# A change to a kernel

A Trainium2 kernel in raw Bass. Each change is traced through the code before it is run; then its result is given, and at the end why.

## The inputs

From the reference program:

~~~python
D_MODEL = 2048
BATCH = 1
SEQ = 256
DEPTH = 1
CHUNK = 64
HG_HEADS = 8
HG_DK = 128
HG_DV = 128
HG_WIDTH = HG_HEADS * HG_DV
AT_HEADS = 16
AT_DH = 64
AT_WIDTH = AT_HEADS * AT_DH
LEFT_CHUNKS = 8
BAND = (LEFT_CHUNKS + 1) * CHUNK
REL_CLIP = 256
N_REL = 2 * REL_CLIP + 1
D_FF = 4 * D_MODEL
N_BRANCH = 2
EPS = 1e-6
D_IN = 4 * HG_WIDTH + 3 * AT_WIDTH + N_BRANCH * D_MODEL
SPLIT_POINTS = (HG_WIDTH, 2 * HG_WIDTH, 3 * HG_WIDTH, 4 * HG_WIDTH,
                4 * HG_WIDTH + AT_WIDTH, 4 * HG_WIDTH + 2 * AT_WIDTH, 4 * HG_WIDTH + 3 * AT_WIDTH)
GRID_W = 64
GM_GROUPS = 8
GM_HEAD = 128
GM_WIDTH = GM_GROUPS * GM_HEAD
CHUNK_2 = 128
NA_HEADS = 16
NA_HEAD_DIM = 64
NA_WIDTH = NA_HEADS * NA_HEAD_DIM
NA_KR = 8
NA_KC = 16
IN_COLS = 2 * GM_WIDTH + 3 * NA_WIDTH + N_BRANCH * D_MODEL
D_FF_2 = 5504
CONV_W = 3
RMS_EPS = 1e-6
LN_EPS = 1e-5
NEG_INF = -1e30
_drawn_inputs = setup_inputs
def setup_inputs(seed=0):
    out = dict(first_inputs(seed))
    for name, value in second_inputs(seed + 1).items():
        if name != "x":
            out[name + "_2"] = value
    return out
def setup_inputs(seed=0):
    import zlib
    import numpy as np
    out = dict(_drawn_inputs(seed))
    spreads = {}
    factors = {'hg_norm_w': 6.794,
     'rel_bias': 5.947,
     'norm_mix_w': 4.459,
     'gm_ln_b_2': 8.0,
     'conv_b_2': 8.0,
     'norm_mlp_w': 8.0}
    for name, (base, spread) in spreads.items():
        noise = np.random.default_rng([zlib.crc32(name.encode()), seed]).standard_normal(out[name].shape)
        drawn = base * np.exp(spread * noise) if base else spread * noise
        out[name] = __import__('jax').numpy.asarray(drawn.astype(out[name].dtype))
    for name, factor in factors.items():
        out[name] = (out[name] * factor).astype(out[name].dtype)
    return out
~~~

## The kernel

This version passes the check below. Parts that the changes do not touch are left out, as marked.

~~~python
from contextlib import ExitStack
import concourse.bass as bass
import numpy as np
from concourse import mybir
F32 = mybir.dt.float32
F32R = mybir.dt.float32r
BF16 = mybir.dt.bfloat16
ALU = mybir.AluOpType
ACT = mybir.ActivationFunctionType
AX_X = mybir.AxisListType.X
ds = bass.ds
P = 128
T = 256
NT = T // P
D = 2048
KD = D // P
HEADS = 8
WIDTH = HEADS * P
FF1 = 4 * D // P
FF2 = 5504 // P
N_REL = 513
RPB_R, RPB_C = 15, 31
# ... lines 23 to 27 left out
NREL_COLS = 384
RPB_BACK = RPB_R * RPB_C - 1 - (10 * RPB_C + 63 + 15)
SLOTS = 5
LEAD = 4
RAW = 4
KB = 8
CHUNK = 512
OUT_ACT = 3 * D // 8
BLOCK = KB * P
class Phase:
    def __init__(self, name, before, iters, blocks, tiles, crosses, shapes=None):
        self.name, self.iters, self.blocks, self.tiles, self.crosses = name, iters, blocks, tiles, crosses
# ... lines 40 to 48 left out
    def block(self, i, b):
        return self.base + self.blocks * i + b
    def tile(self, i, t):
        return self.tbase + self.tiles * i + t
    def cross(self, i, c):
        return self.cbase + self.crosses * i + c
    def slot(self, i, b):
        return self.block(i, b) % SLOTS
    def landed(self, i, b):
        return (self.block(i, b) // SLOTS + 1) * 16
    def size(self, b):
        kt, cols = self.shapes.get(b, (KB, P))
        return kt * cols
    def source(self, i, b):
        return self.start + self.words * i + P * sum(self.size(c) for c in range(b))
class Step:
    def __init__(self, kind, group, t, value=0, half=0):
        self.kind, self.group, self.t, self.value, self.half = kind, group, t, value, half
# ... lines 67 to 79 stand in the diff
        "ffn1last": downs(FF1 // KB - 1),
        "ffn2first": [s for t in range(FF2 % KB) for s in up_steps(-1, t, 2)] + mixed_steps(0, 2, tail),
        "ffn2": mixed_steps(1, 2, downs(0)) + mixed_steps(2, 2, downs(1), 2),
        "ffn2last": downs(FF2 // KB - 1),
    }
# ... lines 85 to 101 stand in the diff
    for name, iters, blocks, tiles, crosses, shapes in plan:
        before = out[name] = Phase(name, before, iters, blocks, tiles, crosses, shapes)
    return out
# ... lines 105 to 114 left out
):
    ph = phases()
    last_phase = ph["ffn2last"]
    with ExitStack() as ctx:
        def sb(name, shape, dt=F32):
            return ctx.enter_context(nc.sbuf_tensor(name, shape, dt))
        def psum(name):
            return ctx.enter_context(nc.psum_tensor(name, [P, 512], F32))
        def sem(name):
            return ctx.enter_context(nc.semaphore(name))
        w_raw = [sb(f"w_raw{s}", [P, BLOCK]) for s in range(SLOTS)]
        w_hi = [sb(f"w_hi{s}", [P, BLOCK], F32R) for s in range(SLOTS)]
        w_lo = [sb(f"w_lo{s}", [P, BLOCK], F32R) for s in range(SLOTS)]
        hT = sb("hT", [P, KD, T])
        XU = sb("XU", [P, KD, 2 * T], F32R)
        XY = sb("XY", [P, KD, 2 * T], F32R)
        G = sb("G", [P, 2 * KD, T])
        Gf = G[:, :, :].rearrange("p a t -> p (a t)")
        U = G[:, 0:KD, :]
        squares = G[:, KD:2 * KD, :]
        sums = sb("sums", [P, 9, P], F32R)
        masks = sb("masks", [P, 9, P], BF16)
        ident = sb("ident", [P, P])
        ones = sb("ones", [P, P])
        cols = sb("cols", [P, P])
        convc = sb("convc", [P, 4, 2 * FF2])
        small = sb("small", [P, 64])
# ... lines 142 to 146 left out
        sqacc = sb("sqacc", [P, 2, T])
        sqb = sb("sqb", [P, 2, T])
        lg_hi = sb("lg_hi", [P, NT, P], F32R)
        lg_lo = sb("lg_lo", [P, NT, P], F32R)
        AT = sb("AT", [P, 3, P])
# ... lines 152 to 154 left out
        probs = sb("probs", [P, NT, 2, T])
        pT = sb("pT", [P, 4, P])
        bias = sb("bias", [P, 2, NREL_COLS])
        soft = sb("soft", [P, 4, 2, 2])
        acc = [psum("acc0"), psum("acc1")]
        acc_first = psum("acc_first")
        psE, psA, psT, psS, psX = (psum(n) for n in ("psE", "psA", "psT", "psS", "psX"))
        C_MIX1, C_MLP1, C_FIN1, C_MIX2, C_FFN2, C_FIN2, C_LB, C_LNG, C_LNB = 0, 16, 32, 48, 64, 80, 96, 112, 120
        eps_rms, eps_ln, hgw = small[:, 0:1], small[:, 1:2], small[:, 2:3]
# ... lines 164 to 166 left out
        tok_r1, tok_ln, tok_ms, tok_rs = (small[:, 40 + 2 * n:42 + 2 * n] for n in range(4))
        val_sum, val_mean, val_sq, val_rs = small[:, 48:52], small[:, 52:54], small[:, 54:56], small[:, 56:58]
        val_banks = [[acc[0], acc[1]], [psA, psE]]
        gain, shift = Gf[:, 0:WIDTH], Gf[:, WIDTH:2 * WIDTH]
# ... lines 171 to 178 left out
        def head2_bank(i, t):
            return acc[(7 * i + t) % 2]
        def values(a):
            return Gf[:, 24 * T + a * WIDTH:24 * T + (a + 1) * WIDTH]
# ... lines 183 to 191 stand in the diff
            j, half = divmod(b, 2)
            return i * 16 + (4 * (j // 2) + 2 * half + j % 2)
        def mixed_before(b, blocks):
            return [b // 2 - 1] if b and b % 2 == 0 else [b // 2] if b == blocks - 1 else []
# ... lines 196 to 199 left out
        def ring_half(group, n):
            return group % 2 * KB + n
        landed = [sem(f"landed{s}") for s in range(SLOTS)]
        hi_done, lo_ready, w_used = sem("hi_done"), sem("lo_ready"), sem("w_used")
        acc_free, cross_ready = sem("acc_free"), sem("cross_ready")
# ... lines 205 to 211 left out
        stat_done, rs_ready = sem("stat_done"), sem("rs_ready")
        names = {}
        def S(name):
            if name not in names:
                names[name] = sem(name)
            return names[name]
        TILE_CREDIT = 2
        block = ctx.enter_context(nc.Block())
        @block.sync
        def _(sp):
# ... lines 222 to 230 left out
            def load_x(q):
                sp.dma_start(hT[:, 2 * q:2 * q + 2, :], x_t[:, 2 * q:2 * q + 2, :]).then_inc(x_in[q], 16)
            def side(name, i, b):
                if name == "heads1" and b == 4:
                    offset = i * (2 * N_REL) + 1
                    sp.wait_ge(S("scores_read1"), i * 2)
                    sp.dma_start(bias[:, :, :], bass.AP(tensor=rel_bias.tensor, offset=offset,
                                                        ap=[[1, P], [N_REL, 2], [1, NREL_COLS]])).then_inc(S("bias1_in"), 16)
                if name == "ffn1last" and b == 0:
                    sp.dma_start(HS[:, 0:2, :, :].rearrange("p a b c -> p (a b c)"), w_s_t).then_inc(S("ws_in"), 16)
                    sp.dma_start(HS[:, 2:4, :, :].rearrange("p a b c -> p (a b c)"),
                                 bass.AP(tensor=mix_bias.tensor, offset=0, ap=[[0, P], [1, WIDTH]])).then_inc(S("bs_in"), 16)
                    sp.dma_start(kTop[:, 0:64], window).then_inc(S("bs_in"), 16)
# ... lines 244 to 249 stand in the diff
                    for r in range(2):
                        for h in range(2):
                            sp.dma_start(
                                bias[64 * r:64 * r + 64, h, :].rearrange("p (j k) -> p j k", k=64),
                                bass.AP(tensor=rpb_back.tensor,
                                        offset=offset + (h * RPB_R * RPB_C + r * RPB_C),
                                        ap=[[1, 64], [RPB_C, 6], [1, 64]])).then_inc(S("bias2_in"), 16)
            load_x(0)
            for name, p in ph.items():
                for i in range(p.iters):
                    for b in range(p.blocks):
                        load(name, p, i, b)
                        side(name, i, b)
                        if name == "vals1" and b < 5:
# ... lines 264 to 282 stand in the diff
                                            start=first and k == 0, stop=last and k == nk - 1 and k % 2 == 1,
                                            skip_group_check=True)
# ... lines 285 to 291 stand in the diff
                        high(k)
                        done = low(k)
# ... lines 294 to 301 stand in the diff
                hi = w_hi[s][:, :].rearrange("p (k n) -> p k n", k=2)
                lo = w_lo[s][:, :].rearrange("p (k n) -> p k n", k=2)
                pe.wait_ge(lo_ready, p.block(0, b) - RAW + 1)
                for k in range(2):
                    pe.wait_ge(*ready(k0 + k))
                    for a in range(NT):
                        bank, first, last = banks[a], k0 + k == 0, k0 + k == KD - 1
                        x_hi, x_lo = (X[:, k0 + k, T * n + a * P:T * n + (a + 1) * P] for n in range(2))
                        nc.tensor.matmul(bank[:, :], x_hi, hi[:, k, :], start=first, stop=False, skip_group_check=True)
                        nc.tensor.matmul(bank[:, :], x_hi, lo[:, k, :], start=False, stop=False, skip_group_check=True)
                        done = nc.tensor.matmul(bank[:, :], x_lo, hi[:, k, :], start=False, stop=last, skip_group_check=True)
                done.then_inc(w_used, 1)
# ... lines 314 to 327 left out
            def one_by_one(s, base):
                return lambda k: (s, base + k + 1)
# ... lines 330 to 462 left out
            def branches(name):
                p = ph[name]
                X = XY if name == "branch1" else XU
                x = name[-1]
                for i in range(p.iters):
                    for b in range(p.blocks):
# ... lines 469 to 478 stand in the diff
                for i in range(p.iters):
                    for b in range(p.blocks):
                        if b % 2 == 0:
                            bank_free(p, i, b // 2)
                        products(p, i, b, acc[b // 2 % 2], X, KB * (b % 2), b % 2 == 0, b % 2 == 1,
                                 operand=one_by_one(S(f"m_ready{name[-1]}"), 0) if b < 2 else None)
# ... lines 485 to 499 stand in the diff
                            rms_sum()
                        tile += s.half
                        continue
                    nk = FF2 % KB if s.group < 0 else KB
# ... lines 504 to 516 stand in the diff
            ffn("ffn1last", 0, XY, XU, S("act1_ready"))
            p = ph["gmv"]
            pe.wait_ge(acc_free, ph["ffn1last"].tile(0, KD - 3) + 1 + TILE_CREDIT)
            for b in range(p.blocks):
                c = b // (KD // 2)
                if b in (KD, 3 * KD // 2):
                    pe.wait_ge(S("gv_ready"), NT * (c - 1))
# ... lines 524 to 532 left out
            def mix(i):
# ... lines 534 to 537 left out
                for n in range(2 * NT):
                    h, a = i + n // NT, n % NT
                    done = nc.tensor.matmul(psA[:, n * P:(n + 1) * P], values(a)[:, h * P:(h + 1) * P],
                                            HS[:, 0:2, :, :].rearrange("p a b c -> p (a b c)")[:, ds(h * P, P)],
                                            start=True, stop=True)
                done.then_inc(S("mix_full"), 1)
# ... lines 544 to 549 left out
            }
            p = ph["heads2"]
            for i in range(p.iters):
# ... lines 553 to 576 stand in the diff
            act.dma_start(cols[:, :], columns).then_inc(v_in, 16)
            act.dma_start(ident[:, :], identity).then_inc(c_in, 16)
            act.preload_act_table_set("natural_log_exp_and_others")
            def round_block(p, i, b):
# ... lines 581 to 585 left out
                if p.block(i, c) >= RAW + SLOTS:
                    act.wait_ge(w_used, p.block(i, c) - SLOTS + 1)
                act.activation(w_hi[s][:, 0:n], w_raw[s][:, 0:n], ACT.Copy).then_inc(hi_done, 1)
            def copy_cross(p, i, c, b, bank):
                act.wait_ge(w_used, p.block(i, b) + 1)
                act.activation(cross[:, p.cross(i, c) % 2, :], bank[:, T:2 * T], ACT.Copy).then_inc(cross_ready, 1)
# ... lines 592 to 669 left out
            def high_of_attention(x, i, X):
                act.wait_ge(S(f"attended{x}"), i + 1)
                act.activation(X[:, ds(i + HEADS, 1), 0:T], psS[:, 0:T].rearrange("p (a t) -> p a t", a=1),
                               ACT.Copy).then_inc(S(f"ybh_ready{x}"), 1)
            for i in range(p.iters):
                for b in range(p.blocks):
# ... lines 676 to 696 left out
                    if b in (6, 8, 10, 12):
# ... lines 698 to 702 left out
                        act.activation(HS[:, 0, :, :], psE[:, :], ACT.Exp).then_inc(S("decay_exp"), 1)
# ... lines 704 to 708 left out
                    if b == 14:
                        act.wait_ge(S("top_full"), i + 1)
                        act.activation(AT[:, 1, :], psE[:, T:T + P], ACT.Copy).then_inc(S("top_copied"), 1)
                        round_next(p, i, b)
                    if b == 16:
                        act.wait_ge(S("o_full"), i + 1)
                        act.activation(wk(0), psE[:, 0:T], ACT.Copy).then_inc(S("o_copied"), 1)
# ... lines 716 to 728 stand in the diff
                p, x = ph[name], name[-1]
                act.wait_ge(S(f"gates_z{x}"), HEADS)
                for i in range(p.iters):
# ... lines 732 to 757 left out
            act.wait_ge(stat_done, 2)
            rstd(rs[:, :], psS[:, 0:T], D, eps_rms, rs1[:, :], rs_ready)
            def next_operand(p, j):
# ... lines 761 to 763 left out
                act.activation(sqb[:, 1, :], hT[:, j, :], ACT.Square,
                               scale=cols[:, C_FIN1 + j:C_FIN1 + j + 1]).then_inc(sq2_ready, 1)
            def ffn1(name, i):
                p, tile, c = ph[name], 0, 0
                for b, s in enumerate(FFN[name]):
# ... lines 769 to 775 stand in the diff
                        c += 1
                    if name == "ffn1last" and b:
                        next_operand(p, b - 1)
                    tile += s.half if s.kind == "up" else 1
# ... lines 780 to 784 left out
            def norms_one():
                act.wait_ge(stat_done, 3)
                link(act.activation(rs[:, :], psS[:, 0:T], ACT.Ln, bias=eps_rms, scale=1.0 / D))
                act.activation(rs1[:, :], rs[:, :], ACT.Exp, scale=-0.5).then_inc(S("rs1_ready"), 1)
# ... lines 789 to 835 left out
            for i in range(p.iters):
                for b in range(p.blocks):
# ... lines 838 to 844 left out
                    if b == 6:
                        act.wait_ge(S("ya_z2"), i + 1)
                        act.activation(XU[:, ds(i, 1), 0:T], work[:, 1:2, 0:T], ACT.Copy).then_inc(S("yah_ready2"), 1)
# ... lines 848 to 855 left out
                    if b == 13:
                        high_of_attention(2, i, XU)
            branches("branch2", XY)
# ... lines 859 to 873 stand in the diff
                if u.value == 0:
                    act.wait_ge(S("gate_conv"), n + 1)
                    act.activation(wk(4), wk(2), ACT.Silu).then_inc(S("gate_silu"), 1)
                else:
                    act.wait_ge(S("act2_z"), n + 1)
                    act.activation(XY[:, ring_half(u.group, u.t), 0:T], wk(5), ACT.Copy).then_inc(S("act2_hi"), 1)
            def ffn2(name, i, late):
                p, tile, c = ph[name], 0, 0
                for b, s in enumerate(FFN[name]):
                    round_block(p, i, b)
                    conv_late(*late)
                    late = (None, 0)
                    if b and complete(FFN[name][b - 1]):
# ... lines 887 to 889 left out
                        ch = n + u.value * FF2
                        act.activation(wk(2 + u.value), work[:, u.value, 0:T], ACT.Identity, scale=convc[:, 0, ds(ch, 1)],
                                       bias=convc[:, 3, ds(ch, 1)]).then_inc(S("conv_first"), 1)
# ... lines 893 to 915 stand in the diff
                act.wait_ge(S("out_scaled1"), c + 1)
                act.dma_start(out[0, P:2 * P, c * OUT_ACT:(c + 1) * OUT_ACT], part).then_inc(S("out_done"), 16)
        @block.gpsimd
        def _(pool):
            def add_square(n):
                pool.wait_ge(sq_ready, n + 1)
                nc.gpsimd.tensor_tensor(sqacc[:, 0, :], sqacc[:, 0, :], sqb[:, 0, :], ALU.add).then_inc(sq_added, 1)
                pool.wait_ge(sq_added, n + 1)
            def clear_sums():
                nc.gpsimd.memset(sqacc[:, :, :], 0.0).then_inc(S("sums_cleared"), 1)
                cleared[0] += 1
                pool.wait_ge(S("sums_cleared"), cleared[0])
            cleared = [0]
            nc.gpsimd.memset(ones[:, :], 1.0).then_inc(S("ones_set"), 1)
# ... lines 930 to 948 left out
            pool.wait_ge(stat_done, 1)
            clear_sums()
            out_projection("out1", 0)
            pool.wait_ge(stat_done, 2)
            clear_sums()
            p = ph["ffn1last"]
            for b in range(p.blocks):
                add_square(KD + b)
                pool.wait_ge(sq2_ready, b + 1)
                nc.gpsimd.tensor_tensor(sqacc[:, 1, :], sqacc[:, 1, :], sqb[:, 1, :], ALU.add).then_inc(sq2_added, 1)
                pool.wait_ge(sq2_added, b + 1)
# ... lines 960 to 972 stand in the diff
            V = nc.vector
            def mark(ins, s, value):
                ins.then_inc(s, 1)
                dve.wait_ge(s, value)
            def low_part(p, i, b):
# ... lines 978 to 981 left out
                dve.wait_ge(hi_done, p.block(i, c) - RAW + 1)
                V.tensor_tensor(w_lo[s][:, 0:n], w_raw[s][:, 0:n], w_hi[s][:, 0:n].bitcast(F32),
                                ALU.subtract).then_inc(lo_ready, 1)
            def tile_sum(p, i, c, b, t, bank, dst):
                dve.wait_ge(cross_ready, p.cross(i, c) + 1)
                mark(V.tensor_tensor(dst, bank[:, 0:T], cross[:, p.cross(i, c) % 2, :], ALU.add), acc_free,
                     p.tile(i, t) + 1 + TILE_CREDIT)
# ... lines 989 to 1047 left out
            def low_of_attention(x, i, X):
                dve.wait_ge(S(f"ybh_ready{x}"), i + 1)
                mark(V.tensor_tensor(X[:, ds(i + HEADS, 1), T:2 * T], psS[:, 0:T].rearrange("p (a t) -> p a t", a=1),
                                     X[:, ds(i + HEADS, 1), 0:T].bitcast(F32), ALU.subtract), S(f"yb_ready{x}"), i + 1)
# ... lines 1052 to 1063 left out
            for i in range(p.iters):
                for b in range(p.blocks):
# ... lines 1066 to 1104 left out
                    if b in (8, 10, 12, 14):
# ... lines 1106 to 1113 left out
                        if h:
                            ins = V.tensor_tensor(AT[:, 2 * a, :], AT[:, 2 * a, :], wk(8)[:, 0:P], ALU.add)
# ... lines 1116 to 1128 left out
                    if b in (11, 13, 15, 17):
                        n = (b - 11) // 2
                        tile_sum(p, i, 5 + n, b, 5 + n, bank, wk(8))
                        ins = V.tensor_tensor(G[:, ds(i * 4 + n, 1), :], work[:, 8:9, 0:T],
# ... lines 1133 to 1137 left out
                    if b == 12:
                        softmax_back(0, P, 1, i)
                    if b == 16:
# ... lines 1141 to 1153 stand in the diff
                    for b in range(p.blocks):
                        low_part(p, i, b)
                        j, half = divmod(b, 2)
# ... lines 1157 to 1169 left out
            def add_to_residual(p, i, b, t, bank, j):
                dve.wait_ge(w_used, p.block(i, b) + 1)
                h = hT[:, ds(j, 1), :]
                link(V.tensor_tensor(h, bank[:, 0:T].rearrange("p (a t) -> p a t", a=1), h, ALU.add))
                mark(V.tensor_tensor(h, bank[:, T:2 * T].rearrange("p (a t) -> p a t", a=1), h, ALU.add), acc_free,
                     p.tile(i, t) + 1 + TILE_CREDIT)
# ... lines 1176 to 1190 left out
            out_projection("out1", XY, 0, C_MLP1)
            dve.wait_ge(rs_ready, 2)
            def ffn1(name, i):
# ... lines 1194 to 1200 stand in the diff
                        n, at = made(name, i, s.group) + s.t, ring_half(s.group, s.t)
                        mark(V.scalar_tensor_tensor(wk(1), wk(0), 0.0, wk(0), ALU.max, ALU.mult), S("act1_z"), n + 1)
                        dve.wait_ge(S("act1_hi"), n + 1)
# ... lines 1204 to 1210 left out
                    tile += s.half if s.kind == "up" else 1
# ... lines 1212 to 1257 left out
            for i in range(p.iters):
                for b in range(p.blocks):
# ... lines 1260 to 1286 left out
                    if b in (7, 9, 11, 13):
                        n = (b - 7) // 2
                        tile_sum(p, i, 3 + n, b, 3 + n, bank, wk(8))
                        ins = V.tensor_tensor(G[:, ds(i * 4 + n, 1), :], work[:, 8:9, 0:T],
# ... lines 1291 to 1312 left out
            def ffn2(name, i, late):
                p, tile, c = ph[name], 0, 0
                for b, s in enumerate(FFN[name]):
                    low_part(p, i, b)
                    if late is not None:
                        low_product(*late)
                        late = None
                    if b and complete(FFN[name][b - 1]):
# ... lines 1321 to 1326 left out
                        ins = V.scalar_tensor_tensor(y, work[:, u.value, 2:T + 2], convc[:, 2, ds(ch, 1)], y, ALU.mult, ALU.add)
                        if u.value == 0:
                            mark(ins, S("gate_conv"), n + 1)
                        else:
                            link(ins)
                            dve.wait_ge(S("gate_silu"), n + 1)
                            mark(V.tensor_tensor(wk(5), wk(4), y, ALU.mult), S("act2_z"), n + 1)
# ... lines 1334 to 1367 stand in the diff
    half = b % 2
    if name == "heads1":
        t = b // 2
        starts = [1, 0, 3, 5, 4]
        col = starts[t] * WIDTH + i * P if t < 5 else (7 * WIDTH + (t - 5) // 2 * D + (t - 5) % 2 * P + i * (2 * P))
# ... lines 1373 to 1376 left out
    if name == "heads2":
        t = b // 2
        starts = [0, 3, 2]
        col = starts[t] * WIDTH + i * P if t < 3 else (5 * WIDTH + (t - 3) // 2 * D + (t - 3) % 2 * P + i * (2 * P))
# ... lines 1381 to 1389 left out
    step = FFN[name][b]
    if name.startswith("ffn1"):
        first = (i * 2 + step.group) * BLOCK
        if step.kind == "up":
            return part(a["w_up"][0], step.half * BLOCK, KB, first + step.t * P)
        return part(a["w_down"][0], first, KB, step.t * P)
# ... lines 1396 to 1404 stand in the diff
def shape_constants():
    t = np.arange(P)
    s_, t_ = t[:, None], t[None, :]
    sums = np.zeros((9, P, P), np.float32)
    masks = np.zeros((9, P, P), np.float32)
    sums[0] = s_ > t_
    sums[8] = s_ <= t_
# ... lines 1412 to 1425 left out
def columns_of(a):
    def cols(v):
# ... lines 1428 to 1433 left out
def kernel(**inputs):
    import concourse.bacc as bacc
    from concourse.bass_utils import run_bass_kernel_spmd
    nc = bacc.Bacc("TRN2", target_bir_lowering=False, num_devices=1, dynamic_dma_scratch_size=1024)
    a = {n: np.asarray(v) for n, v in inputs.items()}
    columns, constants = columns_of(a), shape_constants()
# ... lines 1440 to 1446 stand in the diff
    args.append(nc.dram_tensor("out_dram", (1, T, D), F32, kind="ExternalOutput").ap())
    two_blocks(nc, *args)
    r = run_bass_kernel_spmd(nc, [arrays], core_ids=[0])
    return r.results[0]["out_dram"]
~~~

## The check

Each version is built for the chip and then run in the instruction-level simulator with its race detector on. The run must end, and the outputs must be finite and agree with the reference within bounds. A version can fail by a data race, a semaphore race, a deadlock, NaN or inf, wrong values, a read of memory that it has not written, or a refusal by the build. The simulator fills memory that was never written with NaN and refuses most reads of bytes that still belong to an earlier tile.

## Change 1, to the kernel above

~~~diff
--- before.py
+++ after.py
@@ -67,13 +67,14 @@
 def up_steps(group, t, values):
     return [Step("up", group, t, value, half) for value in range(values) for half in range(2)]
 def mixed_steps(group, values, down, late=0):
-    share = len(down) // KB
+    share = -(-len(down) // KB)
+    late = max(late, KB * share - len(down))
     ends = [max(0, (t + 1) * share - late) for t in range(KB - 1)] + [len(down)]
     return [s for t in range(KB) for s in up_steps(group, t, values) + down[ends[t - 1] if t else 0:ends[t]]]
 def ffn_steps():
     def downs(group):
         return [Step("down", group, j) for j in range(KD)]
-    tail = [Step("down", -1, j) for j in range(0, KD, 2)]
+    tail = [Step("down", -1, j) for j in range(FF2 % KB * (D // CHUNK) // 2)]
     return {
         "ffn1first": [s for t in range(KB) for s in up_steps(0, t, 1)] + mixed_steps(1, 1, downs(0)),
         "ffn1": mixed_steps(2, 1, downs(1)) + mixed_steps(3, 1, downs(2)),
@@ -85,17 +86,21 @@
 FFN = ffn_steps()
 def ffn_counts(name):
     ups = sum(s.kind == "up" and s.half == 1 for s in FFN[name])
-    downs = sum((2 if s.group < 0 else 1) for s in FFN[name] if s.kind == "down")
+    downs = sum(s.kind == "down" for s in FFN[name]) if name.startswith("ffn1") else 0
     return len(FFN[name]), ups + downs, ups
+def down_units(step):
+    nk = FF2 % KB if step.group < 0 else KB
+    return [(u // nk, u % nk, nk) for u in (2 * step.t, 2 * step.t + 1)]
+def chunk_number(name, i, group, c):
+    return (0 if group < 0 else i * 2 + group + 1) * (D // CHUNK) + c
 def phases():
-    tail = {b: (FF2 % KB, 2 * P) for b, s in enumerate(FFN["ffn2first"]) if s.kind == "down"}
     plan = [("vals1", 1, 32, 0, 0, None), ("heads1", HEADS, 18, 9, 9, None), ("branch1", 2, 16, 16, 16, None), ("out1", 2, 16, 8, 0, None),
             ("ffn1first", 1, *ffn_counts("ffn1first"), None),
             ("ffn1", FF1 // KB // 2 - 1, *ffn_counts("ffn1"), None),
             ("ffn1last", 1, *ffn_counts("ffn1last"), None),
             ("gmv", 1, 32, 0, 0, None), ("heads2", HEADS, 14, 7, 7, None),
             ("branch2", 2, 16, 16, 16, None), ("out2", 2, 16, 8, 0, None),
-            ("ffn2first", 1, *ffn_counts("ffn2first"), tail),
+            ("ffn2first", 1, *ffn_counts("ffn2first"), None),
             ("ffn2", FF2 // KB // 2, *ffn_counts("ffn2"), None),
             ("ffn2last", 1, *ffn_counts("ffn2last"), None)]
     out, before = {}, None
@@ -183,9 +188,18 @@
         def wk(n):
             return work[:, n, 0:T]
         four_banks = [acc[0], acc[1], psT, psX]
-        def ffn_bank(name, t):
-            shift = -ffn_counts(name)[1] % 4 if name.endswith("first") else 0
+        def ffn_bank(p, i, t):
+            if p.name.startswith("ffn2"):
+                return up_banks[(p.tile(i, t) - ph["ffn2first"].tbase) % 3]
+            shift = -ffn_counts(p.name)[1] % 4 if p.name.endswith("first") else 0
             return four_banks[(t + shift) % 4]
+        up_banks = [acc[0], acc[1], acc_first]
+        down_banks = [[psT, psX], [psE, psA]]
+        final_row = Gf[:, NT * D:(NT + 1) * D]
+        final_last = Gf[:, (NT + 1) * D:(NT + 1) * D + NT * CHUNK]
+        square_sums = small[:, 48:56]
+        def token_part(a, c):
+            return Gf[:, a * D + c * CHUNK:a * D + (c + 1) * CHUNK]
         def complete(step):
             return step.kind == "up" and step.half == 1
         def gate_of(i, b):
@@ -244,6 +258,9 @@
                     sp.wait_ge(S("mz_ready1"), KD)
                     sp.dma_start(Gf[:, 0:2 * WIDTH],
                                  bass.AP(tensor=norm_rows.tensor, offset=0, ap=[[0, P], [1, 2 * WIDTH]])).then_inc(S("bs_in"), 16)
+                if name == "ffn2first" and b == 0:
+                    sp.wait_ge(S("mz_ready2"), KD)
+                    sp.dma_start(final_row, bass.AP(tensor=norm_rows.tensor, offset=2 * WIDTH, ap=[[0, P], [1, D]])).then_inc(S("bs_in"), 16)
                 if name == "heads2" and b == 4:
                     offset = i * (2 * RPB_R * RPB_C) + RPB_BACK
                     sp.wait_ge(S("scores_read2"), i * 2)
@@ -264,19 +281,20 @@
                             for q in ((1,), (2,), (3,), (4, 5), (6, 7))[b]:
                                 load_x(q)
             for c in range(2):
-                sp.wait_ge(S("out_scaled0"), c + 1)
+                sp.wait_ge(S("out_scaled0"), 2 * c + 1)
                 sp.dma_start(out[0, 0:P, c * D // 2:(c + 1) * D // 2], Gf[:, c * D // 2:(c + 1) * D // 2])\
                   .then_inc(S("out_done"), 16)
-            sp.wait_ge(S("out_scaled0"), 3)
+            sp.wait_ge(S("out_scaled0"), 4)
             sp.dma_start(out[0, P:2 * P, 2 * OUT_ACT:D], Gf[:, D + 2 * OUT_ACT:2 * D]).then_inc(S("out_done"), 16)
             sp.wait_ge(S("out_done"), 16 * 5)
         @block.tensor
         def _(pe):
-            def products(p, i, b, bank, X, k0, first, last, nk=KB, col=0, width=P, operand=None):
+            def products(p, i, b, bank, X, k0, first, last, nk=KB, col=0, width=P, operand=None, ks=None, used=1):
                 s = p.slot(i, b)
                 hi = w_hi[s][:, 0:nk * width].rearrange("p (k n) -> p k n", k=nk)
                 lo = w_lo[s][:, 0:nk * width].rearrange("p (k n) -> p k n", k=nk)
-                if col == 0:
+                ks = range(nk) if ks is None else ks
+                if col == 0 and ks[0] == 0:
                     pe.wait_ge(lo_ready, p.block(i, b) - RAW + 1)
                 def high(k):
                     return nc.tensor.matmul(bank[:, :], hi[:, k, col:col + P], X[:, k0 + k, :],
@@ -285,7 +303,7 @@
                 def low(k):
                     return nc.tensor.matmul(bank[:, 0:T], lo[:, k, col:col + P], X[:, k0 + k, 0:T],
                                             start=False, stop=last and k == nk - 1 and k % 2 == 0, skip_group_check=True)
-                for k in range(nk):
+                for k in ks:
                     if operand is not None:
                         pe.wait_ge(*operand(k0 + k))
                     if k % 2 == 0:
@@ -294,8 +312,8 @@
                     else:
                         low(k)
                         done = high(k)
-                if col + P == width:
-                    done.then_inc(w_used, 1)
+                if col + P == width and used:
+                    done.then_inc(w_used, used)
             def value_products(p, b, X, banks, ready):
                 c, k0 = b // (KD // 2), 2 * (b % (KD // 2))
                 s = p.slot(0, b)
@@ -469,10 +487,16 @@
                         pe.wait_ge(acc_free, p.tile(i, b) - 3 + TILE_CREDIT)
                         if b < 2:
                             pe.wait_ge(acc_free, p.tbase - 1 + b + TILE_CREDIT)
-                        if b == 1:
+                        if i + b == 0:
+                            pe.wait_ge(S(f"ya_ready{x}"), HEADS - 1)
+                            products(p, i, b, four_banks[0], X, 0, True, True, ks=range(KB - 1), used=0)
+                        elif i == 0 and b == 1:
                             pe.wait_ge(S(f"yb_ready{x}"), HEADS)
-                        products(p, i, b, four_banks[b % 4], X, KB * (b % 2), True, True,
-                                 operand=one_by_one(S(f"ya_ready{x}"), 0) if b == 0 else None)
+                            products(p, i, b, four_banks[1], X, KB, True, True, used=0)
+                            pe.wait_ge(S(f"ya_ready{x}"), HEADS)
+                            products(p, i, 0, four_banks[0], X, 0, True, True, ks=(KB - 1,), used=2)
+                        else:
+                            products(p, i, b, four_banks[b % 4], X, KB * (b % 2), True, True)
             def out_projection(name):
                 p = ph[name]
                 X = XU if name == "out1" else XY
@@ -485,15 +509,16 @@
             branches("branch1")
             out_projection("out1")
             def ffn_bank_free(p, i, t):
-                back = 1 if p.name.endswith("first") and t < 4 else 3
+                two = p.name.startswith("ffn2")
+                back = 1 if p.name.endswith("first") and t < (2 if two else 4) else 2 if two else 3
                 pe.wait_ge(acc_free, p.tile(i, t) - back + TILE_CREDIT)
-            def ffn(name, i, X, A, ready, finish=None, operand=None, sums=0):
+            def ffn(name, i, X, A, ready, operand=None, sums=0):
                 p, tile, waited = ph[name], 0, set()
                 for b, s in enumerate(FFN[name]):
                     if s.kind == "up":
                         if s.half == 0:
                             ffn_bank_free(p, i, tile)
-                        products(p, i, b, ffn_bank(name, tile), X, KB * s.half, s.half == 0, s.half == 1,
+                        products(p, i, b, ffn_bank(p, i, tile), X, KB * s.half, s.half == 0, s.half == 1,
                                  operand=operand if b < 2 else None)
                         if sums and b == 1:
                             pe.wait_ge(sq_added, sums)
@@ -504,13 +529,32 @@
                     if s.group not in waited:
                         pe.wait_ge(ready, made(name, i, s.group) + nk)
                         waited.add(s.group)
-                    for c in range(2 if s.group < 0 else 1):
+                    if name.startswith("ffn2"):
+                        token_downs(p, i, b, s, A)
+                    else:
                         ffn_bank_free(p, i, tile)
-                        products(p, i, b, ffn_bank(name, tile), A, ring_half(s.group, 0), True, True, nk,
-                                 c * P, 2 * P if s.group < 0 else P)
+                        products(p, i, b, ffn_bank(p, i, tile), A, ring_half(s.group, 0), True, True)
                         tile += 1
-                    if finish is not None and s.t >= 2:
-                        finish(s.t - 2)
+            def token_downs(p, i, b, s, A):
+                slot = p.slot(i, b)
+                hi = w_hi[slot][:, :].rearrange("p (k n) -> p k n", k=2)
+                lo = w_lo[slot][:, :].rearrange("p (k n) -> p k n", k=2)
+                pe.wait_ge(lo_ready, p.block(i, b) - RAW + 1)
+                for e, (c, k, nk) in enumerate(down_units(s)):
+                    g = chunk_number(p.name, i, s.group, c)
+                    if k == 0 and g >= 2:
+                        pe.wait_ge(S("chunk_out"), NT * (g - 1))
+                    for a in range(NT):
+                        bank = down_banks[g % 2][a]
+                        if k == 0 and s.group < 0:
+                            for j in range(4):
+                                nc.tensor.matmul(bank[:, j * P:(j + 1) * P], hT[:, 4 * c + j, a * P:(a + 1) * P], ident[:, :],
+                                                 start=j == 0, stop=False, skip_group_check=True)
+                        x_hi, x_lo = (A[:, ring_half(s.group, k), T * n + a * P:T * n + (a + 1) * P] for n in range(2))
+                        nc.tensor.matmul(bank[:, :], x_hi, hi[:, e, :], start=k == 0 and s.group >= 0, stop=False, skip_group_check=True)
+                        nc.tensor.matmul(bank[:, :], x_hi, lo[:, e, :], start=False, stop=False, skip_group_check=True)
+                        done = nc.tensor.matmul(bank[:, :], x_lo, hi[:, e, :], start=False, stop=k == nk - 1, skip_group_check=True)
+                done.then_inc(w_used, 1)
             ffn("ffn1first", 0, XY, XU, S("act1_ready"), operand=one_by_one(x_ready, 0), sums=KD)
             for i in range(ph["ffn1"].iters):
                 ffn("ffn1", i, XY, XU, S("act1_ready"))
@@ -553,24 +597,10 @@
                 in_tiles(p, i, XY, after2, lambda t: head2_bank(i, t))
             branches("branch2")
             out_projection("out2")
-            def output_transposes(j):
-                pe.wait_ge(S("hw_ready"), j + 1)
-                bank = (psE, psA)[j % 2]
-                if j >= 2:
-                    pe.wait_ge(S("out_copied"), j - 1)
-                for a in range(NT):
-                    done = nc.tensor.transpose(bank[:, a * P:(a + 1) * P], sqb[:, j % 2, a * P:(a + 1) * P], ident[:, :])
-                done.then_inc(S("outT_full"), 1)
             ffn("ffn2first", 0, XU, XY, S("act2_ready"), operand=one_by_one(x_ready, 2 * KD), sums=3 * KD)
             for i in range(ph["ffn2"].iters):
                 ffn("ffn2", i, XU, XY, S("act2_ready"))
-            ffn("ffn2last", 0, XU, XY, S("act2_ready"), output_transposes)
-            output_transposes(KD - 2)
-            output_transposes(KD - 1)
-            pe.wait_ge(S("sqf_added"), KD)
-            for a in range(NT):
-                done = nc.tensor.matmul(psT[:, a:a + 1], sqacc[:, 0, a * P:(a + 1) * P], ones[:, 0:1], start=True, stop=True)
-            done.then_inc(S("out_sum"), 1)
+            ffn("ffn2last", 0, XU, XY, S("act2_ready"))
         @block.scalar
         def _(act):
             link = Link(act, act_step)
@@ -716,13 +746,15 @@
                         evac_pT(0, 1, i)
                         evac_pT(1, 1, i)
                         round_next(p, i, b)
+                        if i == HEADS - 1:
+                            act.preload_act_table_set("natural_log_exp_and_others")
                     if b == 17:
+                        high_of_attention(1, i, XY)
                         act.wait_ge(S("o_sum"), i + 1)
                         link(act.activation(wk(5), psE[:, 0:T], ACT.Ln, bias=eps_rms, scale=1.0 / P))
                         act.activation(wk(5), wk(5), ACT.Exp, scale=-0.5).then_inc(S("o_rstd"), 1)
                         act.wait_ge(S("ya_z1"), i + 1)
                         act.activation(XY[:, ds(i, 1), 0:T], work[:, 0:1, 0:T], ACT.Copy).then_inc(S("yah_ready1"), 1)
-                        high_of_attention(1, i, XY)
             def free_cross(p, i, t):
                 act.wait_ge(acc_free, p.tile(i, t) - 1 + TILE_CREDIT)
             def branches(name, X):
@@ -769,7 +801,7 @@
                     round_block(p, i, b)
                     if s.kind == "up" and s.half:
                         free_cross(p, i, tile)
-                        copy_cross(p, i, c, b, ffn_bank(name, tile))
+                        copy_cross(p, i, c, b, ffn_bank(p, i, tile))
                         n = made(name, i, s.group) + s.t
                         act.wait_ge(S("act1_z"), n + 1)
                         act.activation(XU[:, ring_half(s.group, s.t), 0:T], wk(1), ACT.Copy).then_inc(S("act1_hi"), 1)
@@ -859,15 +891,14 @@
             out_projection("out2", XU, 2, C_FFN2)
             act.wait_ge(stat_done, 5)
             rstd(rs[:, :], psS[:, 0:T], D, eps_rms, rs1[:, :], rs_ready)
-            def final_tile(p, j):
-                act.wait_ge(acc_free, p.tile(0, j) + 1 + TILE_CREDIT)
-                if j >= 2:
-                    act.wait_ge(S("sqf_added"), j - 1)
-                act.activation(wk(6 + j % 2), hT[:, j, :], ACT.Square).then_inc(S("sqf_ready"), 1)
-                if j >= 2:
-                    act.wait_ge(S("outT_full"), j - 1)
-                act.activation(sqb[:, j % 2, :], hT[:, j, :], ACT.Copy,
-                               scale=cols[:, C_FIN2 + j:C_FIN2 + j + 1]).then_inc(S("hw_ready"), 1)
+            def final_squares(c):
+                g = chunk_number("ffn2last", 0, FF2 // KB - 1, c)
+                for a in range(NT):
+                    act.wait_ge(S("chunk_out"), NT * g + a + 1)
+                    if NT * c + a >= 2:
+                        act.wait_ge(S("sqf_added"), NT * c + a - 1)
+                    act.activation(probs[:, a, :, :].rearrange("p b c -> p (b c)"), token_part(a, c), ACT.Square,
+                                   accum_out=square_sums[:, 4 * a + c:4 * a + c + 1]).then_inc(S("sqf_added"), 1)
             def conv_late(u, n):
                 if u is None:
                     return
@@ -893,23 +924,23 @@
                         late = (u, n)
                     if complete(s):
                         free_cross(p, i, tile)
-                        copy_cross(p, i, c, b, ffn_bank(name, tile))
+                        copy_cross(p, i, c, b, ffn_bank(p, i, tile))
                         c += 1
-                    if name == "ffn2last" and b:
-                        final_tile(p, b - 1)
-                    tile += s.half if s.kind == "up" else (2 if s.group < 0 else 1)
+                    if name == "ffn2last" and b and b % 4 == 0:
+                        final_squares(b // 4 - 1)
+                    tile += s.half if s.kind == "up" else 0
                 return late
             late = ffn2("ffn2first", 0, (None, 0))
             for i in range(ph["ffn2"].iters):
                 late = ffn2("ffn2", i, late)
             act.preload_act_table_set("natural_log_exp_and_others")
             ffn2("ffn2last", 0, late)
-            final_tile(ph["ffn2last"], KD - 1)
+            final_squares(D // CHUNK - 1)
             act.wait_ge(S("out_sum"), 1)
-            link(act.activation(small[:, 4:6], psT[:, 0:NT], ACT.Ln, bias=eps_rms, scale=1.0 / D))
+            link(act.activation(small[:, 4:6], tok_r1, ACT.Ln, bias=eps_rms, scale=1.0 / D))
             act.activation(small[:, 6:8], small[:, 4:6], ACT.Exp, scale=-0.5).then_inc(S("out_rstd"), 1)
             act.wait_ge(S("out_rstd"), 1)
-            act.wait_ge(S("out_copied"), KD)
+            act.wait_ge(S("out_copied"), NT * 3)
             for c in range(2):
                 part = Gf[:, D + c * OUT_ACT:D + (c + 1) * OUT_ACT]
                 act.activation(part, part, ACT.Copy, scale=small[:, 7:8]).then_inc(S("out_scaled1"), 1)
@@ -960,13 +991,6 @@
             pool.wait_ge(stat_done, 4)
             clear_sums()
             out_projection("out2", 2)
-            pool.wait_ge(stat_done, 5)
-            clear_sums()
-            p = ph["ffn2last"]
-            for b in range(p.blocks):
-                pool.wait_ge(S("sqf_ready"), b + 1)
-                nc.gpsimd.tensor_tensor(sqacc[:, 0, :], sqacc[:, 0, :], wk(6 + b % 2), ALU.add).then_inc(S("sqf_added"), 1)
-                pool.wait_ge(S("sqf_added"), b + 1)
         @block.vector
         def _(dve):
             link = Link(dve, dve_step)
@@ -1141,13 +1165,13 @@
                         dve.wait_ge(S("o_copied"), i + 1)
                         mark(V.tensor_tensor(wk(4), wk(0), wk(0), ALU.mult), S("o_sq"), i + 1)
                     if b == 17:
+                        low_of_attention(1, i, XY)
                         dve.wait_ge(S("o_rstd"), i + 1)
                         link(V.tensor_tensor(wk(0), wk(0), wk(5), ALU.mult))
                         mark(V.tensor_tensor(wk(0), wk(0), wk(3), ALU.mult), S("ya_z1"), i + 1)
                         dve.wait_ge(S("yah_ready1"), i + 1)
                         mark(V.tensor_tensor(XY[:, ds(i, 1), T:2 * T], work[:, 0:1, 0:T],
                                              XY[:, ds(i, 1), 0:T].bitcast(F32), ALU.subtract), S("ya_ready1"), i + 1)
-                        low_of_attention(1, i, XY)
             def branches(name, X):
                 p, x = ph[name], name[-1]
                 for i in range(p.iters):
@@ -1194,7 +1218,7 @@
                 p, tile, c = ph[name], 0, 0
                 for b, s in enumerate(FFN[name]):
                     low_part(p, i, b)
-                    bank = ffn_bank(name, tile)
+                    bank = ffn_bank(p, i, tile)
                     if s.kind == "up" and s.half:
                         tile_sum(p, i, c, b, tile, bank, wk(0))
                         link(V.tensor_tensor(wk(0), wk(0), rs[:, :], ALU.mult))
@@ -1334,34 +1358,47 @@
                             late = (n, at)
                     if complete(s):
                         z = work[:, s.value, 1:T + 1]
-                        tile_sum(p, i, c, b, tile, ffn_bank(name, tile), z)
+                        tile_sum(p, i, c, b, tile, ffn_bank(p, i, tile), z)
                         mark(V.tensor_tensor(z, z, rs[:, :], ALU.mult), S("conv_z"),
                              (made(name, i, s.group) + s.t) * 2 + s.value + 1)
                         c += 1
                     if s.kind == "down":
-                        for k in range(2 if s.group < 0 else 1):
-                            add_to_residual(p, i, b, tile + k, ffn_bank(name, tile + k), s.t + k)
-                        if name == "ffn2last" and s.t >= 3:
-                            copy_out(s.t - 3)
-                    tile += s.half if s.kind == "up" else (2 if s.group < 0 else 1)
+                        for chunk, k, nk in down_units(s):
+                            if k == nk - 1:
+                                chunk_out(p, i, b, s.group, chunk)
+                        if name == "ffn2last" and b and b % 4 == 0:
+                            for a in range(NT):
+                                weigh(a, b // 4 - 1, token_part(a, b // 4 - 1))
+                    tile += s.half if s.kind == "up" else 0
                 return late
-            def copy_out(j):
-                dve.wait_ge(S("outT_full"), j + 1)
-                o = Gf[:, 0:NT * D].rearrange("p (a n) -> p a n", a=NT)[:, :, j * P:(j + 1) * P]
-                mark(V.tensor_copy(o, (psE, psA)[j % 2][:, 0:T].rearrange("p (a n) -> p a n", a=NT)), S("out_copied"), j + 1)
+            def chunk_out(p, i, b, group, c):
+                dve.wait_ge(w_used, p.block(i, b) + 1)
+                g = chunk_number(p.name, i, group, c)
+                for a in range(NT):
+                    bank, h = down_banks[g % 2][a][:, :], token_part(a, c)
+                    mark(V.tensor_copy(h, bank) if group < 0 else V.tensor_tensor(h, bank, h, ALU.add), S("chunk_out"), NT * g + a + 1)
+            def weigh(a, c, dst):
+                if c < D // CHUNK - 1:
+                    dve.wait_ge(S("sqf_added"), NT * c + a + 1)
+                if a + c == 0:
+                    dve.wait_ge(S("bs_in"), 64)
+                mark(V.tensor_tensor(dst, token_part(a, c), final_row[:, c * CHUNK:(c + 1) * CHUNK], ALU.mult), S("out_copied"), NT * c + a + 1)
             late = ffn2("ffn2first", 0, None)
             for i in range(ph["ffn2"].iters):
                 late = ffn2("ffn2", i, late)
             ffn2("ffn2last", 0, late)
-            copy_out(KD - 3)
-            copy_out(KD - 2)
-            copy_out(KD - 1)
+            near = D - CHUNK
+            for a in range(NT):
+                weigh(a, D // CHUNK - 1, final_last[:, a * CHUNK:(a + 1) * CHUNK])
+            dve.wait_ge(S("sqf_added"), NT * (D // CHUNK))
+            mark(V.tensor_reduce(tok_r1, square_sums.rearrange("p (a c) -> p a c", a=NT), AX_X, ALU.add), S("out_sum"), 1)
             dve.wait_ge(S("out_rstd"), 1)
-            for c in range(2):
-                part = Gf[:, c * D // 2:(c + 1) * D // 2]
+            for c0, c1 in ((0, D // 2), (D // 2, near)):
+                part = Gf[:, c0:c1]
                 V.tensor_scalar(part, part, small[:, 6:7], None, ALU.mult).then_inc(S("out_scaled0"), 1)
-            rest = Gf[:, D + 2 * OUT_ACT:2 * D]
-            V.tensor_scalar(rest, rest, small[:, 7:8], None, ALU.mult).then_inc(S("out_scaled0"), 1)
+            for a in range(NT):
+                V.tensor_scalar(token_part(a, D // CHUNK - 1), final_last[:, a * CHUNK:(a + 1) * CHUNK], small[:, 6 + a:7 + a], None, ALU.mult)\
+                 .then_inc(S("out_scaled0"), 1)
 def weight_block(a, name, i, b):
     def part(w, row, ntiles, col, ncols=P):
         return w[row:row + ntiles * P, col:col + ncols].reshape(ntiles, P, ncols).transpose(1, 0, 2)
@@ -1396,9 +1433,7 @@
     first = 0 if step.group < 0 else (FF2 % KB) * P + (i * 2 + step.group) * BLOCK
     if step.kind == "up":
         return part(a["w_up_2"][0], step.half * BLOCK, KB, first + (step.t + step.value * FF2) * P)
-    if step.group < 0:
-        return part(a["w_down_2"][0], 0, FF2 % KB, step.t * P, 2 * P)
-    return part(a["w_down_2"][0], first, KB, step.t * P)
+    return np.concatenate([part(a["w_down_2"][0], first + k * P, 1, c * CHUNK, CHUNK) for c, k, nk in down_units(step)], axis=1)
 def weight_stream(a):
     return np.concatenate([np.ravel(weight_block(a, name, i, b))
                            for name, p in phases().items() for i in range(p.iters) for b in range(p.blocks)])
@@ -1440,7 +1475,7 @@
     arrays = {"weights": weight_stream(a), "x_t": a["x"][0].T.reshape(KD, P, T).transpose(1, 0, 2),
               "columns": columns["columns"], "conv_columns": columns["conv_columns"], "hg_norm": columns["hg_norm"],
               "rel_bias": a["rel_bias"], "w_s_t": a["gm_w_s_2"][0].transpose(2, 0, 1).reshape(P, WIDTH), "mix_bias": a["gm_b_s_2"],
-              "norm_rows": np.concatenate([a["gm_ln_g_2"], a["gm_ln_b_2"]], 1),
+              "norm_rows": np.concatenate([a["gm_ln_g_2"], a["gm_ln_b_2"], np.reshape(a["norm_final_2"], (1, -1))], 1),
               "rpb_back": a["na_rpb_2"][0].reshape(2 * HEADS, RPB_R * RPB_C)[:, ::-1]} | constants
     arrays = {f"in_{n}": np.ascontiguousarray(v) for n, v in arrays.items()}
     args = [nc.dram_tensor(n, a.shape, F32, kind="ExternalInput").ap() for n, a in arrays.items()]
~~~

### Trace

1. The hunks in order.
- `mixed_steps` rounds `share` up and derives `late`; `tail` becomes 6 down steps.
- `ffn_counts` gives ffn2 no down tiles; `down_units` and `chunk_number` are new; the `tail` shapes go.
- `ffn_bank(p, i, t)` rotates ffn2 ups over acc0, acc1, acc_first. New names: `down_banks`, `final_row`, `final_last`, `square_sums`, `token_part`.
- SP loads `final_row` (`bs_in`), and the output waits change.
- `products` gains `ks` and `used`; `branches` defers the last k of block 0.
- `token_downs` replaces feature-major downs; output transposes go.
- ACT and DVE move attention ahead of ya in heads1 and add a table preload; `final_squares` replaces `final_tile`; the Pool squares go.
- DVE gets `chunk_out`, `weigh` and a new tail. The host repacks the `w_down_2` blocks and `norm_rows`.

2. Step lists. FF2 = 43, so FF2 % KB = 3 and FF2 // KB = 5. `tail` has 3*4//2 = 6 steps and 12 units with nk = 3: step 0 is (c0,k0),(c0,k1); step 1 is (c0,k2),(c1,k0); step 5 is (c3,k1),(c3,k2). In `mixed_steps`, share = 1, late = 2, ends = 0,0,1,2,3,4,5,6, so all six are emitted. Sixteen downs give share 2 and late unchanged; the last gets `[len(down)]`. Sixteen steps with nk = 8 give units 0..31, chunks 0..3. `chunk_number` yields 0..3 for the tail, 4..7 and 8..11 at i = 0, 12..15 and 16..19 at i = 1, and 20..23 in ffn2last. It has no gap.

3. Do the host blocks match? Each `part(..., 1, c * CHUNK, CHUNK)` is (P,1,512); two joined on axis 1 give (P,2,512), 1024 words, equal to BLOCK, and the PE view is `k=2`. Rows are `first + k * P`, with first 0 for the tail and 3*P + group*1024 otherwise. The layouts agree.

4. Up banks and `acc_free`. Tile n raises `acc_free` to n+3. With back = 2, `tile - 2 + 2` means tile-3 is done, which fits three banks. At ffn2first t = 0, back 1 demands tbase-2, out2's last acc0 tile by `acc[b // 2 % 2]`; t = 1 demands tbase-1, on acc1. t = 2 takes acc_first, no out2 bank. Could a down still be counted as a tile? `tile += s.half if s.kind == "up" else 0` on ACT and DVE, and PE adds only `s.half`, matching `ffn_counts`. Crosses equal tiles, so `free_cross` (tile-2 done) guards the two-entry `cross`.

5. Down banks. Chunk g uses psT/psX for even g and psE/psA for odd g. PE waits `chunk_out >= NT*(g-1)`: g = 2 needs 2, and DVE has marked chunk 0 with 1 and 2. g = 4 needs 6, the value after chunk 2; g = 23 needs 44, after chunk 21. DVE reads after `w_used` of the block with k = nk-1. In tail step 1 the same block also starts chunk 1, but in psE/psA. While DVE reads one pair PE fills the other, so the collision the Trainium skill describes on its PSUM page does not arise. For g = 0 and 1 there is no wait; psT/psX were last branch2 tiles, whose `acc_free` out2 has already passed, psA belongs to heads2 and psE to gmv.

6. Is the residual seed correct? For the tail, `hT[:, 4*c+j, tokens]` against `ident` puts token rows in column block j. Only j = 0 has start. The PSUM page says that start clears the whole bank's bits over written quadrants, so j = 1..3 overwrite clear columns, and the weight matmuls with start False then add over all 512. For group >= 0, k = 0 starts afresh. `hT` is final: PE waited `x_ready` over all KD features, and no `add_to_residual` remains in ffn2. Operands are 128x128 by 128x512, one bank.

7. Can PE and DVE block each other in the downs? The DVE wait for `w_used` at step b needs PE block b, which needs its weights (prepared by earlier `low_part` calls), the activations, and chunk g-2 from an earlier step. Tail step 3 starts g = 2, whose predecessor left at DVE step 1. Activations of group -1 precede the first tail down by three group-0 ups. There is no cycle. XY ring halves: group 1 writes half 1 only after its up blocks, which follow all group -1 downs on PE and are awaited through `w_used`.

8. Deferred k in `branches`. At i = b = 0, `ks` is 0..6 with `used=0`; start falls at k = 0 and no stop. Block 1 runs into acc1 after `yb_ready`; then k = 7 of block 0 issues low and high with stop at k = 7 odd. `then_inc(w_used, 2)` accounts for both blocks. Does withholding it starve block 1? Its `lo_ready` value is `block - RAW + 1`, and weights run several blocks ahead (`RAW`, `LEAD` = 4), while ACT's wait `w_used >= block(c) - SLOTS + 1` at c = 4 asks for nothing past the block before 0. The left-out body of `round_block` sets c; the ahead-by-four reading rests on LEAD. `ya_ready >= 7` covers features 0..6, and 8 covers feature 7. Blocks 0 and 1 stay resident: a slot's `w_hi` and `w_lo` are overwritten only after `w_used`.

9. heads1 reorder. ACT now waits `attended1` before `o_sum`; DVE waits `ybh_ready1` first. The pT evacuations that attention needs were at b == 16, ahead of both. PE's order between `attended` and `o_sum` is left out, but the printed attention chain does not consume ya, so no circular wait shows. The psE reuse lines for the next head are left out too. The preload names the Ln/Exp set for the following Ln and Exp.

10. `final_row` occupies Gf 4096..6143 and `final_last` 6144..7167, inside 8192. The load waits `mz_ready2 >= KD`, and SP reaches it only when loading ffn2first, five slots beyond late out2, so gates are consumed. `bs_in` increments printed are mix_bias 16, window 16, ln rows 16, final 16, total 64, exactly the wait. `norm_rows` offset 2048 with length 2048 fits 4096 columns. Whether `norm_final_2` is the input's name lies in unprinted code.

11. Squares. Each ACTIVATE waits `chunk_out >= 2g+a+1`, writes `probs[:, a]` (2*256 = 512) and its own `square_sums` column 4a+c. Scratch reuse waits index n-2 as `sqf_added >= n-1`: c = 1, a = 0 waits 1. Columns 48..55 overlap `val_sum`, long since consumed. DVE's in-place `weigh` for c = 0..2 waits `sqf_added >= 2c+a+1`; at b = 4 chunk 20 was finished at b = 3. The last chunk goes to `final_last`, so ACT's read is undisturbed, and `sqf_added >= 8` precedes its overwrite.

12. Tail. The reduce of (2,4) gives two sums in `tok_r1`, marked `out_sum`; ACT then makes the rstd. ACT scales 0..1535 of token half 1 after `out_copied >= 6`, that is chunks 0..2. DVE's `out_scaled0` runs: 1 for 0..1023, 2 for 1024..1535, 3 for the last chunk a = 0, 4 for a = 1. SP waits 1, 3 and 4, matching its three stores; with ACT's two, `out_done` reaches 80. The removed Pool loop took `sqf_ready`, `hw_ready` and `outT_full` along with every printed waiter.

13. Weighing: no printed line yields a fault. The riskiest new access is PE refilling the down banks while DVE drains them; `pe.wait_ge(S("chunk_out"), NT * (g - 1))` closes it. Residual doubt sits in the left-out heads1 lines after the reorder and the deferred `w_used`. The forecast is a pass.

Verdict before the run: it passes the check (chance of passing: 82 in 100).

### Result

The version passed the check. It also gave the right result on a Trainium2 chip.

## Why change 1 passed

A near version failed with a data race:

~~~text
PsumBankConflict: PSUM bank conflict (core 0): DVE READ(acc0) and the earlier PE WRITE(acc0) both use PSUM bank 0, partitions 0-31, and nothing orders them: the earlier instruction is PE instruction #11919 and engine DVE is only synchronized with PE instructions through #11903.
Prior Instruction I-15641 :  PE Matmult out=[dt.float32@acc0_set:[[512, 128], [1, 512]]] in=[dt.float32r@XU_set+7680:[[8192, 128], [1, 512]], dt.float32r@w_hi0_set+896:[[1024, 128], [1, 128]]] start_tensor_calc=False stop_tensor_calc=True tile_size=(128, 128) tile_position=(0, 0)  update:S[w_used]++1
[cut]
~~~

From that version to this one:

~~~diff
--- before.py
+++ after.py
@@ -549,5 +549,6 @@
                         if k == 0 and s.group < 0:
                             for j in range(4):
-                                nc.tensor.transpose(bank[:, j * P:(j + 1) * P], hT[:, 4 * c + j, a * P:(a + 1) * P], ident[:, :])
+                                nc.tensor.matmul(bank[:, j * P:(j + 1) * P], hT[:, 4 * c + j, a * P:(a + 1) * P], ident[:, :],
+                                                 start=j == 0, stop=False, skip_group_check=True)
                         x_hi, x_lo = (A[:, ring_half(s.group, k), T * n + a * P:T * n + (a + 1) * P] for n in range(2))
                         nc.tensor.matmul(bank[:, :], x_hi, hi[:, e, :], start=k == 0 and s.group >= 0, stop=False, skip_group_check=True)
@@ -1363,7 +1364,7 @@
                         c += 1
                     if s.kind == "down":
-                        for c, k, nk in down_units(s):
+                        for chunk, k, nk in down_units(s):
                             if k == nk - 1:
-                                chunk_out(p, i, b, s.group, c)
+                                chunk_out(p, i, b, s.group, chunk)
                         if name == "ffn2last" and b and b % 4 == 0:
                             for a in range(NT):
~~~

The easiest break is the name `c` in DVE's `ffn2`. It counts cross tiles: `tile_sum(p, i, c, b, tile, ...)` waits `cross_ready >= p.cross(i, c) + 1`. That wait orders DVE behind PE, since ACT's `copy_cross` first waits `w_used`. The passing line `for chunk, k, nk in down_units(s)` leaves the counter alone.

The near version wrote `for c, k, nk`. By the first tail down 12 tiles exist (six of group -1, six of group 0). Step 0's units are both chunk 0, so `c` becomes 0. Tile 12 then waits for a count long since met. `up_banks[12 % 3]` is acc0, the bank in the message. The PE instruction reads `XU_set+7680`, feature 15, and ends an up tile with stop. DVE is synchronized 16 instructions earlier, and one block issues 16 matmuls. So tile 12 is likely the pair; the message prints no tile number.

The deciding rule is in the code (the wait's argument) and the message. The PSUM page makes TensorE writing and VectorE reading one bank and quadrant at once a chip error.

The other differing line replaces `transpose` by `matmul` with `start=j == 0`. The message says nothing of it, and its effect alone was not run. By the PSUM page, one start leaves the later columns' bits clear, so j = 1..3 overwrite there and set them; no further start in the group clears the bits, so the seed stays and the weights add.

The trace in hindsight. The forecast was right, with a gap: steps 4 to 7 closed bank reuse and the seed, but none tested whether the new down loop disturbs `c`, the counter `tile_sum` waits on. Step 4's "Crosses equal tiles" needed that.

Step 12 is false in "The removed Pool loop took `sqf_ready`, `hw_ready` and `outT_full`": that loop held `sqf_ready` and `sqf_added` only; the other two were between ACT, PE and DVE. Step 3's row offset leaves out `i * 2`: the code has `(i * 2 + step.group) * BLOCK`, so its "group*1024" is wrong for ffn2 at i = 1.

Step 8 rests on the unprinted setting of the look-ahead index in `round_block`, step 9 on unprinted PE order, step 10 on the unprinted inputs having the name `norm_final_2`. The pass settles these three for this build, and the reported chip run gave the right result.

To carry over. When a loop with tuple targets is added inside a function that carries a counter, check each target against the counters whose values later waits use.
